# A change to a kernel

A Trainium2 kernel in Tile. Each change is traced through the code before it is run; then its result is given, and at the end why.

## The inputs

From the reference program:

~~~python
D_MODEL = 2048
BATCH = 1
SEQ = 512
DEPTH = 1
DEC_BATCH = 8
DEC_SEQ = 1
PAST_LEN = 2048
PAGE_SIZE = 128
N_HEADS = 8
N_KV_HEADS = 2
HEAD_DIM = 128
Q_PER_KV = N_HEADS // N_KV_HEADS
ATTN_WIDTH = N_HEADS * HEAD_DIM
KV_WIDTH = N_KV_HEADS * HEAD_DIM
IDX_HEADS = 16
IDX_DIM = 128
TOPK_MAX = 256
Q_BLOCK = 128
GMLP_WIDTH = 1024
GMLP_GROUPS = 8
GMLP_GROUP_DIM = GMLP_WIDTH // GMLP_GROUPS
CHUNK = 128
RMS_EPS = 1e-6
LN_EPS = 1e-5
SPLIT_SIZES = (ATTN_WIDTH, KV_WIDTH, KV_WIDTH, IDX_HEADS * IDX_DIM, IDX_HEADS, IDX_DIM, ATTN_WIDTH,
               GMLP_WIDTH, GMLP_WIDTH, GMLP_WIDTH, D_MODEL, D_MODEL)
IN_WIDTH = sum(SPLIT_SIZES)
kernel_name = "dsa_gmlp_gated_hybrid_step"
_first_inputs = setup_inputs
_narrow_inputs = setup_inputs
~~~

The reference program's inputs, by name, type and shape:

~~~text
x_prompt: float32 [1, 512, 2048]
x_sample: float32 [8, 1, 2048]
cache_k: float32 [1, 160, 128, 2, 128]
cache_v: float32 [1, 160, 128, 2, 128]
cache_k_idx: float32 [1, 160, 128, 128]
page_table: int32 [8, 16]
norm_in_g: float32 [1, 2048]
w_in: float32 [1, 2048, 11920]
w_proj_a: float32 [1, 1024, 2048]
w_proj_b: float32 [1, 1024, 2048]
w_out: float32 [1, 2048, 2048]
ln_g: float32 [1, 1024]
ln_b: float32 [1, 1024]
w_spatial: float32 [1, 8, 128, 128]
b_spatial: float32 [1, 8, 128]
norm_f_g: float32 [2048]
~~~

## The kernel

This version passes the check below. Parts that the changes do not touch are left out, as marked.

~~~python
from concourse import mybir
import concourse.bass as bass
import concourse.tile as tile
from concourse.masks import make_identity
from concourse._compat import with_exitstack
F32 = mybir.dt.float32
F32R = mybir.dt.float32r
I32 = mybir.dt.int32
U32 = mybir.dt.uint32
AF = mybir.ActivationFunctionType
ALU = mybir.AluOpType
AX = mybir.AxisListType
P = 128
D = 2048
NS = 8
S = 512
T = NS + S
HALF = T // 2
KT = D // P
NB = S // P
HD = 128
NIH = 16
GW = 1024
PAST = 2048
NPAGE = 16
TOPS = 256
TOPP = 128
C_Q, C_K, C_V, C_QI, C_WI, C_KI = 0, 1024, 1280, 1536, 3584, 3600
C_ZA, C_U, C_VB, C_ZB, C_GA, C_GB = 3728, 4752, 5776, 6800, 7824, 9872
SCALE = HD ** -0.5
WSCALE = (NIH ** -0.5) * (HD ** -0.5)
NEG = -1.0e30
GONE = -3.0e38
SLOTS = 37
LOOK = 2
GA_AHEAD = 4
NQI = T - P
DVE_SHARE = 0.9
DVE_MOST = 6000.0
def pos(c):
    return (c - 1) % NB
def off(c):
    return NS + P * pos(c)
@with_exitstack
def kernel_body(
    ctx, tc, x_prompt, x_sample, cache_k, cache_v, cache_k_idx, page_table, norm_in_g, w_in,
    w_proj_a, w_proj_b, w_out, ln_g, ln_b, w_spatial, b_spatial, norm_f_g,
    y_prompt, y_sample, new_k_p, new_v_p, new_ki_p, new_k_s, new_v_s, new_ki_s, new_gv_s,
):
    nc = tc.nc
    V = {"dve": 0.0, "credit": 0.0}
    class Counted:
        def __getattr__(self, name):
            f = getattr(nc.vector, name)
            def g(out, *a, **k):
# ... lines 56 to 58 left out
                if name in ("match_replace", "max_index"):
                    n = a[0].shape[-1] if name == "match_replace" else a[1].shape[-1]
                    n = max(n, out.shape[-1])
                elif name in ("max", "bn_stats", "tensor_reduce"):
                    src = k.get("in_", a[0] if a else None)
                    n = 1
                    for d in src.shape[1:]:
                        n *= d
                V["dve"] += 66 + n * (0.6 if name in ("tensor_scalar", "tensor_copy") else 1.042)
                return f(out, *a, **k)
            return g
    vec = Counted()
    const = ctx.enter_context(tc.tile_pool(name="const", bufs=1))
    hpool = ctx.enter_context(tc.tile_pool(name="hpool", bufs=1))
    wraw = ctx.enter_context(tc.tile_pool(name="wraw", bufs=3))
    wspl = ctx.enter_context(tc.tile_pool(name="wspl", bufs=LOOK + 1))
    pools = {}
    dram = ctx.enter_context(tc.tile_pool(name="scratch", bufs=1, space=bass.MemoryType.DRAM))
    psm = ctx.enter_context(tc.tile_pool(name="psm", bufs=2, space=bass.MemoryType.PSUM))
    pss = ctx.enter_context(tc.tile_pool(name="pss", bufs=4, space=bass.MemoryType.PSUM))
    ctx.enter_context(tc.manual_schedule())
    xp = x_prompt[0]
    xs = x_sample.rearrange("b o d -> (b o) d")
    yp = y_prompt[0]
    ys = y_sample.rearrange("b o d -> (b o) d")
    w_in2 = w_in[0]
    def TT(name, shape=(P, T), dt=F32):
        return pools["t"].tile(list(shape), dt, tag="t", name=name)
    def SB(name, shape=(P, 512)):
        return pss.tile(list(shape), F32, tag="s", name=name)
    def f32(ap):
        return ap.bitcast(F32)
    def mm3(out, ah, al, bh, bl, start, stop):
        nc.tensor.matmul(out, lhsT=ah, rhs=bh, start=start, stop=False)
        nc.tensor.matmul(out, lhsT=ah, rhs=bl, start=False, stop=False)
        nc.tensor.matmul(out, lhsT=al, rhs=bh, start=False, stop=stop)
    def sub(out, a, b):
        vec.tensor_tensor(out, a, b, op=ALU.subtract)
    def add(out, a, b):
        vec.tensor_tensor(out, a, b, op=ALU.add)
    def mul(out, a, b):
        vec.tensor_tensor(out, a, b, op=ALU.mult)
    def hilo(hi, lo, src):
        nc.scalar.activation(hi, src, AF.Copy)
        sub(lo, src, f32(hi))
    def halves(t):
        return t.rearrange("p (a n) -> p a n", a=2)
    ident = const.tile([P, P], F32, name="ident")
    make_identity(nc, ident)
    cbias = const.tile([P, P], F32, name="cbias")
    nc.gpsimd.memset(cbias, 0.0)
    nc.gpsimd.affine_select(out=cbias, in_=cbias, compare_op=ALU.is_ge, fill=NEG, base=0,
                            pattern=[[-1, P]], channel_multiplier=1)
    gT = const.tile([P, KT], F32, name="gT")
    newt = const.tile([P, 16], F32, name="newt")
    def rsqrt(r, v):
        n, w = v.shape
        nc.scalar.activation(r, v, AF.Sqrt)
        vec.reciprocal(r, r)
        t = newt[:n, :w]
        if w == 1:
            vec.scalar_tensor_tensor(t, r, v, r, op0=ALU.mult, op1=ALU.mult)
        else:
            mul(t, r, r)
            mul(t, t, v)
        vec.tensor_scalar(t, t, -0.5, 1.5, op0=ALU.mult, op1=ALU.add)
        mul(r, r, t)
    groups = []
    def group(ap, col, nk, rhs, evacs, cuts=((0, HALF), (HALF, T))):
        groups.append((ap, col, nk, rhs, evacs, cuts))
    hT_hi = hpool.tile([P, KT, T], F32R, name="hT_hi")
    hT_lo = hpool.tile([P, KT, T], F32R, name="hT_lo")
    def rhs_h(k):
        return hT_hi[:, k, :], hT_lo[:, k, :]
    raws = []
    chunks = []
    raw_tiles = {}
    spl_tiles = {}
    state = {"raw": 0, "ps": None}
    def build():
        for ap, col, nk, rhs, evacs, cuts in groups:
            r0 = len(raws)
            for kc in range(nk // 8):
                raws.append((ap, col, kc))
            for u in range(2):
                for kc in range(nk // 8):
                    chunks.append(dict(raw=r0 + kc, u=u, kc=kc, first=kc == 0, last=kc == nk // 8 - 1,
                                       free=u == 1, rhs=rhs, evac=evacs[u], cuts=cuts))
    def load_raw(halved=False):
        r = state["raw"]
        if r >= len(raws):
            return
        ap, col, kc = raws[r]
        t = wraw.tile([P, 8, 256], F32, name="raw")
        src = ap[kc * 1024:(kc + 1) * 1024, col:col + 256].rearrange("(k p) c -> p k c", p=P)
        for c0, c1 in ((0, P), (P, 2 * P)) if halved else ((0, 2 * P),):
            nc.sync.dma_start(t[:, :, c0:c1], src[:, :, c0:c1])
        raw_tiles[r] = t
        state["raw"] = r + 1
    def split(i):
        if i >= len(chunks):
            return
        ch = chunks[i]
        src = raw_tiles[ch["raw"]][:, :, ch["u"] * P:(ch["u"] + 1) * P]
        hi = wspl.tile([P, 8, P], F32R, name="whi")
        lo = wspl.tile([P, 8, P], F32R, name="wlo")
        for k in range(0, 8, 2 if i == 0 else 8):
            e = k + (2 if i == 0 else 8)
            hilo(hi[:, k:e], lo[:, k:e], src[:, k:e])
        spl_tiles[i] = (hi, lo)
        if ch["free"]:
            del raw_tiles[ch["raw"]]
            load_raw()
    def main_chunk(i, hook=None):
        ch = chunks[i]
        if ch["first"]:
            state["ps"] = psm.tile([P, 2, 512], F32, name="pm")
        ps = state["ps"]
        hi, lo = spl_tiles.pop(i)
        for k in range(8):
            kt = ch["kc"] * 8 + k
            if hook is not None:
                hook(kt)
            rh, rl = ch["rhs"](kt)
            for j, (w, a) in enumerate(((hi, rh), (hi, rl), (lo, rh))):
                for h, (t0, t1) in enumerate(ch["cuts"]):
                    nc.tensor.matmul(ps[:, h, :t1 - t0], lhsT=w[:, k, :], rhs=a[:, t0:t1],
                                     start=(ch["first"] and k == 0 and j == 0),
                                     stop=(ch["last"] and k == 7 and j == 2))
        return ps
    jobs, back = [], []
    def start(gen):
        jobs.append(gen)
    qsi = const.tile([P, NS, NIH], F32, name="qsi")
    qs = const.tile([P, NS, 8], F32, name="qs")
    zs = const.tile([P, 8, NS], F32, name="zs")
    wrow = const.tile([P, NB, NIH], F32, name="wrow")
    wrow_s = const.tile([NS, NIH], F32, name="wrow_s")
    kiTs = const.tile([P, NS], F32, name="kiTs")
    row = const.tile([NS, PAST + 1], F32, name="row")
    idxu = const.tile([NS, TOPS], U32, name="idxu")
    ridx = const.tile([P, 2, NS], I32, name="ridx")
    newm = const.tile([P, 2, NS], I32, name="newm")
    pt8 = const.tile([NS, NPAGE], I32, name="pt8")
    kidx_ix = const.tile([P, NS, 4], I32, name="kidx_ix")
    wsd = dram.tile([1, NS * NIH], F32, name="wsd")
    srd = dram.tile([NS, PAST], F32, name="srd")
    kd = dram.tile([NS, 256], F32, name="kd")
    vd = dram.tile([NS, 256], F32, name="vd")
    mixd = dram.tile([KT, P, T], F32, name="mixd")
    evacs_of = {}
    ob, oa = {}, {}
    def lz(name, *a):
        return lambda ps: evacs_of[name](*a)(ps)
    for j in range(0, 16, 2):
        group(w_in2, C_QI + j * P, KT, rhs_h, [lz("evac_qi", j), lz("evac_qi", j + 1)], ((0, NQI),))
    for kind, col in (("k", C_K), ("v", C_V)):
        group(w_in2, col, KT, rhs_h, [lz("evac_kv", kind, 0), lz("evac_kv", kind, 1)])
    for j in range(0, 8, 2):
        group(w_in2, C_VB + j * P, KT, rhs_h, [lz("evac_vb", j), lz("evac_vb", j + 1)])
    for j4 in (0, 4):
        for j in (j4, j4 + 2):
            group(w_in2, C_U + j * P, KT, rhs_h, [lz("evac_u", j), lz("evac_u", j + 1)])
        for j in (j4, j4 + 2):
            group(w_in2, C_ZB + j * P, KT, rhs_h, [lz("evac_zb", j), lz("evac_zb", j + 1)])
    for j in range(0, 16, 2):
        group(w_in2, C_GB + j * P, KT, rhs_h, [lz("evac_g", ("b", j)), lz("evac_g", ("b", j + 1))])
        group(w_proj_b[0], j * P, 8, lambda k: ob[k], [lz("evac_yb", j), lz("evac_yb", j + 1)])
    for j in range(0, 8, 2):
        group(w_in2, C_Q + j * P, KT, rhs_h, [lz("evac_q", j), lz("evac_q", j + 1)])
    for j in range(0, 8, 2):
        group(w_in2, C_ZA + j * P, KT, rhs_h, [lz("evac_za", j), lz("evac_za", j + 1)])
    ga = [(w_in2, C_GA + j * P, KT, rhs_h, [lz("evac_ga", j), lz("evac_ga", j + 1)]) for j in range(0, 16, 2)]
    ya = [(w_proj_a[0], j * P, 8, lambda k: oa[k], [lz("evac_ya", j), lz("evac_ya", j + 1)]) for j in range(0, 16, 2)]
    n = GA_AHEAD // 2
    order = ga[:n]
    for j in range(8):
        order.append(ya[j]) if j + n >= 8 else order.extend([ya[j], ga[j + n]])
    for g in order:
        group(*g)
    for j in range(0, 16, 2):
        group(w_out[0], j * P, KT, rhs_h, [lz("evac_out", j), lz("evac_out", j + 1)])
    build()
    sqw = const.tile([1, 1], F32, name="sqw")
    nc.scalar.activation(sqw, ident[:1, :1], AF.Sqrt)
    p0_cm = tc.tile_pool(name="rows", bufs=1)
    p0 = p0_cm.__enter__()
    xw = {}
    xst = p0.tile([NS, D], F32, name="xst")
    nc.sync.dma_start(xst, xs)
    for c in (1, 2, 3):
        xw[c] = p0.tile([P, D], F32, name=f"xw{c}")
        nc.sync.dma_start(xw[c], xp[c * P:(c + 1) * P])
        if c == 1:
            g16 = const.tile([KT, P], F32, name="g16")
            nc.sync.dma_start(g16, norm_in_g[0].rearrange("(k p) -> k p", p=P))
    load_raw(halved=True)
    load_raw()
    ptT = const.tile([NPAGE, NS], I32, name="ptT")
    nc.sync.dma_start(ptT, page_table.rearrange("b g -> g b"))
    nc.sync.dma_start(pt8, page_table)
    g16T = SB("g16T")
    nc.tensor.transpose(g16T[:, :KT], g16, ident[:KT, :KT])
    def kidx_rows_of():
        rhs9 = const.tile([NPAGE, NS + 1], F32, name="rhs9")
# ... lines 264 to 266 left out
        E16 = const.tile([NPAGE, P], F32, name="E16")
# ... lines 268 to 272 left out
        pcol = const.tile([P, 1], F32, name="pcol")
        nc.gpsimd.iota(pcol, pattern=[[0, 1]], base=0, channel_multiplier=1,
                       allow_small_or_imprecise_dtypes=True)
        q4 = const.tile([P, 4], F32, name="q4")
# ... lines 277 to 279 left out
        ps = SB("pgp")
        nc.tensor.matmul(ps[:, :NS + 1], lhsT=E16, rhs=rhs9, start=True, stop=True)
        yield
        seg4 = const.tile([P, 1], F32, name="seg4")
        vec.tensor_scalar(seg4, ps[:, NS:NS + 1], -32.0, None, op0=ALU.mult)
        vec.scalar_tensor_tensor(seg4, pcol, 4.0, seg4, op0=ALU.mult, op1=ALU.add)
        pg32 = const.tile([P, NS], F32, name="pg32")
        vec.tensor_scalar(pg32, ps[:, :NS], 32.0, seg4[:, 0:1], op0=ALU.mult, op1=ALU.add)
        vec.tensor_tensor(kidx_ix, pg32.unsqueeze(2).to_broadcast([P, NS, 4]),
                          q4.unsqueeze(1).to_broadcast([P, NS, 4]), op=ALU.add)
    ss = const.tile([P, 5, 2], F32, name="ss")
    rstd = const.tile([P, 5], F32, name="rstd")
    var = const.tile([P, 5], F32, name="var")
    junk = p0.tile([P, D], F32, name="junk")
    def square_sum(x, n, out):
        nc.scalar.activation(junk[:n], x, AF.Square, accum_out=out)
    def finish_stats(c, n, s):
        vec.tensor_scalar(var[:n, c:c + 1], s, 1.0 / D, 1e-6, op0=ALU.mult, op1=ALU.add)
        rsqrt(rstd[:n, c:c + 1], var[:n, c:c + 1])
    def row_tile(c, q):
        return xw[c][:, q * 512:(q + 1) * 512]
    def h_cols(ps, c0, c1, k):
        nc.scalar.activation(hT_hi[:, k, c0:c1], ps, AF.Copy, scale=gT[:, k:k + 1])
        vec.scalar_tensor_tensor(hT_lo[:, k, c0:c1], ps, gT[:, k:k + 1], f32(hT_hi[:, k, c0:c1]),
                                 op0=ALU.mult, op1=ALU.subtract)
    square_sum(xst, NS, ss[:NS, 4, 0:1])
    finish_stats(4, NS, ss[:NS, 4, 0:1])
    vec.tensor_scalar(xst, xst, rstd[:NS, 4:5], None, op0=ALU.mult)
    psx = SB("xsT", (P, KT, NS))
    for k in range(KT):
        nc.tensor.transpose(psx[:, k, :], xst[:, k * P:(k + 1) * P], ident[:NS, :NS])
    for c in (1, 2, 3):
        square_sum(xw[c], P, ss[:, c, 0:1])
        finish_stats(c, P, ss[:, c, 0:1])
        if c == 1:
            nc.scalar.activation(gT, g16T[:, :KT], AF.Copy)
        for q in range(4):
            vec.tensor_scalar(row_tile(c, q), row_tile(c, q), rstd[:, c:c + 1], None, op0=ALU.mult)
        if c == 1:
            xsg = const.tile([P, KT, NS], F32, name="xsg")
            mul(xsg, psx, gT.unsqueeze(2).to_broadcast([P, KT, NS]))
            hilo(hT_hi[:, :, 0:NS], hT_lo[:, :, 0:NS], xsg)
    def h_tile(k):
        if k >= KT:
            return
        ps = SB("xT")
        for c in (1, 2, 3):
            nc.tensor.transpose(ps[:, pos(c) * P:(pos(c) + 1) * P], xw[c][:, k * P:(k + 1) * P], ident)
        h_cols(ps[:, :3 * P], off(1), off(0), k)
    def first_block():
        x0 = [TT("x0", (P, 512)) for _ in range(4)]
        for q in range(4):
            nc.sync.dma_start(x0[q], xp[0:P, q * 512:(q + 1) * 512])
        yield
        jk = TT("jk", (P, 512))
        s4 = const.tile([P, 4], F32, name="s4")
        for q in range(4):
            nc.scalar.activation(jk, x0[q], AF.Square, accum_out=s4[:, q:q + 1])
        vec.tensor_reduce(ss[:, 0, 0:1], in_=s4, axis=AX.X, op=ALU.add)
        finish_stats(0, P, ss[:, 0, 0:1])
        for q in range(4):
            vec.tensor_scalar(x0[q], x0[q], rstd[:, 0:1], None, op0=ALU.mult)
        yield
        for k0 in range(0, KT, 4):
            ps = SB("x0T")
            for k in range(4):
                nc.tensor.transpose(ps[:, k * P:(k + 1) * P], x0[k0 // 4][:, k * P:(k + 1) * P], ident)
            yield
            for k in range(4):
                h_cols(ps[:, k * P:(k + 1) * P], off(0), T, k0 + k)
        start(wiki())
    wk_raw = []
    def load_wiki():
        for j in range(6):
            n = min(3, KT - 3 * j)
            t = TT("wkr", (P, n, 144))
            nc.sync.dma_start(t, w_in2[j * 384:j * 384 + n * P, C_WI:C_WI + 144].rearrange(
                "(k p) c -> p k c", p=P))
            wk_raw.append(t)
    def wiki():
# ... lines 360 to 365 left out
        yield
        def window(off):
            ps = SB("wkp")
            for k in range(KT):
                hi, lo = wk[k // 3]
                mm3(ps[:, :144], hT_hi[:, k, off:off + P], hT_lo[:, k, off:off + P],
                    hi[:, k % 3, :], lo[:, k % 3, :], k == 0, k == KT - 1)
            return ps
        kirow = TT("kirow", (P, NB, HD))
        kisr = TT("kisr", (NS, HD))
        def evac(c, ps):
            nc.scalar.activation(wrow[:, c, :], ps[:, :NIH], AF.Copy, scale=WSCALE)
            vec.tensor_copy(kirow[:, c, :], ps[:, NIH:144])
        p1, p2 = window(off(1)), window(off(2))
# ... lines 380 to 388 left out
        pt = SB("kiT")
# ... lines 390 to 403 left out
    qix = {}
    def evac_qi(h):
        def f(ps):
            hi, lo = TT("qih", (P, NQI), F32R), TT("qil", (P, NQI), F32R)
            hilo(hi, lo, ps[:, 0, :NQI])
            nc.scalar.activation(qsi[:, :, h], ps[:, 0, :NS], AF.Copy)
            qix[h] = (hi, lo)
        return f
# ... lines 412 to 441 left out
    def prompt_top():
        for b in (1, 2, 3):
            add(acc[b][:, P * b:], acc[b][:, P * b:], cbias)
        top = const.tile([P, NB, 8], F32, name="top")
        for _ in range(TOPP // 8):
            for b in (3, 2, 1):
                vec.max(top[:, b, :], acc[b])
                vec.match_replace(acc[b], top[:, b, :], acc[b], GONE)
                yield
        for b in (1, 2, 3):
            vec.tensor_scalar(acc[b], acc[b], GONE, NEG, op0=ALU.not_equal, op1=ALU.mult)
# ... lines 453 to 455 left out
    def gather_kidx(i):
        if i >= len(pieces):
            return
        b, q = pieces[i]
        t = TT("kg", (P, 512))
        nc.gpsimd.indirect_dma_start(
            out=t, out_offset=None, in_=kidx_rows,
            in_offset=bass.IndirectOffsetOnAxis(ap=kidx_ix[:, b, q:q + 1], axis=0))
        kg[i] = t
# ... lines 465 to 526 left out
    def sample_top():
        tops = const.tile([NS, 8], F32, name="tops")
        for r in range(TOPS // 8):
            ix = idxu[:, r * 8:(r + 1) * 8]
            for op in range(3):
                if op == 0:
                    vec.max(tops, row)
                elif op == 1:
                    vec.max_index(ix, tops, row)
                else:
                    vec.match_replace(row, tops, row, GONE)
                yield
        dl = const.tile([NS, NPAGE], F32, name="dl")
        io = const.tile([NS, NPAGE], F32, name="io")
        nc.gpsimd.iota(io, pattern=[[1, NPAGE]], base=0, channel_multiplier=0,
                       allow_small_or_imprecise_dtypes=True)
        dd = const.tile([NS, NPAGE], F32, name="dd")
        vec.tensor_copy(dl, pt8)
        sub(dl, dl, io)
        vec.tensor_scalar(dl, dl, 128.0, None, op0=ALU.mult)
        vec.tensor_copy(dd, dl)
        sub(dd[:, 1:], dl[:, 1:], dl[:, :NPAGE - 1])
        idf = TT("idf", (NS, TOPS))
        new = TT("new", (NS, TOPS))
        rf = TT("rf", (NS, TOPS))
        hot = TT("hot", (NS, TOPS))
        vec.tensor_copy(idf, idxu)
        vec.tensor_scalar(new, idf, float(PAST) - 0.5, None, op0=ALU.is_gt)
        vec.tensor_scalar(idf, idf, float(PAST - 1), None, op0=ALU.min)
        yield
        for j in range(NPAGE):
            vec.tensor_scalar(hot, idf, 128.0 * j - 0.5, dd[:, j:j + 1], op0=ALU.is_gt, op1=ALU.mult)
            add(rf, idf if j == 0 else rf, hot)
            if j % 4 == 3:
                yield
        start(sample_rows(rf, new))
    def sample_rows(rf, new):
        pt = SB("ridp", (P, 4, NS))
        for hh in range(2):
            nc.tensor.transpose(pt[:, hh, :], rf[:, hh * P:(hh + 1) * P], ident[:NS, :NS])
            nc.tensor.transpose(pt[:, 2 + hh, :], new[:, hh * P:(hh + 1) * P], ident[:NS, :NS])
        yield
        vec.tensor_copy(ridx, pt[:, 0:2, :])
        vec.tensor_copy(newm, pt[:, 2:4, :])
        V["ridx"] = True
    kf, vrows = {}, {}
    kvs = {"k": const.tile([NS, 2, HD], F32, name="krow_s"), "v": const.tile([NS, 2, HD], F32, name="vrow_s")}
    def evac_kv(kind, j):
        def f(ps):
            t = TT("kvf", (P, T))
            nc.scalar.activation(halves(t), ps[:, :, :HALF], AF.Copy)
            if kind == "k":
                kf[j] = t
            start(kv_rows(kind, j, t))
        return f
    def kv_rows(kind, j, t):
        pt = SB("kvp")
        for c in range(NB):
            nc.tensor.transpose(pt[:, c * P:(c + 1) * P], t[:, off(c):off(c) + P], ident)
        yield
        r = TT("kvr", (P, NB, HD))
        vec.tensor_copy(r, pt.rearrange("p (c d) -> p c d", c=NB))
        out = (new_k_p if kind == "k" else new_v_p)[0, 0, :, j, :]
# ... lines 590 to 592 left out
        p2 = SB("kvs")
# ... lines 594 to 599 left out
    G = {}
    def gmlp_setup():
# ... lines 602 to 628 left out
        ones = const.tile([1, P], F32, name="ones1")
# ... lines 630 to 634 left out
        G["w00"] = const.tile([P, 8], F32, name="w00")
        vec.tensor_copy(G["w00"], p0[:, :8])
    vr, vsr = {}, [None, None]
    stats = const.tile([P, NB, 8, 6], F32, name="stats")
    stats_s = const.tile([NS, 8, 6], F32, name="stats_s")
    mv = const.tile([P, 5, 2], F32, name="mv")
    lrs = const.tile([P, 5], F32, name="lrs")
    vnTs = const.tile([P, 8, NS], F32, name="vnTs")
    pre, tz = {}, {}
    def evac_vb(g):
        def f(ps):
            t = TT("vbf", (P, T))
            nc.scalar.activation(halves(t), ps[:, :, :HALF], AF.Gelu)
            start(vb_rows(g, t))
        return f
    def vb_rows(g, t):
        pt = SB("vbp")
        for c in range(NB):
            nc.tensor.transpose(pt[:, c * P:(c + 1) * P], t[:, off(c):off(c) + P], ident)
        p2 = SB("vbs")
        nc.tensor.transpose(p2[:NS, :P], t[:, :NS], ident)
        yield
        if g % 4 == 0:
            vsr[g // 4] = TT("vsr", (NS, 512))
        vr[g] = TT("vr", (P, NB, P))
        nc.scalar.activation(vr[g], pt.rearrange("p (c d) -> p c d", c=NB), AF.Copy)
        sl = vsr[g // 4][:, (g % 4) * P:(g % 4 + 1) * P]
        vec.tensor_copy(sl, p2[:NS, :P])
        for c in range(NB):
            vec.bn_stats(stats[:, c, g, :], vr[g][:, c, :])
        vec.bn_stats(stats_s[:, g, :], sl)
        if g == 7:
            yield
            for c in range(NB):
                vec.bn_aggr(mv[:, c, :], stats[:, c, :, :])
            nc.gpsimd.memset(mv[:, 4, :], 1.0)
            vec.bn_aggr(mv[:NS, 4, :], stats_s)
            vec.tensor_scalar(var, mv[:, :, 1], 1e-5, None, op0=ALU.add)
            rsqrt(lrs, var)
            yield
            for a in range(2):
                vec.tensor_scalar(vsr[a], vsr[a], mv[:NS, 4, 0:1], lrs[:NS, 4:5],
                                        op0=ALU.subtract, op1=ALU.mult)
                mul(vsr[a], vsr[a], G["lng"][a][:NS])
                add(vsr[a], vsr[a], G["lnb"][a][:NS])
                nc.gpsimd.dma_start(new_gv_s[0, :, 0, a * 512:(a + 1) * 512], vsr[a])
            p3 = SB("vnTp", (P, 8, NS))
            for k in range(8):
                nc.tensor.transpose(p3[:, k, :], vsr[k // 4][:, (k % 4) * P:(k % 4 + 1) * P], ident[:NS, :NS])
            yield
            vec.tensor_copy(vnTs, p3)
            for k in range(8):
                for c in range(NB):
                    vec.tensor_scalar(vr[k][:, c, :], vr[k][:, c, :], mv[:, c, 0:1], lrs[:, c:c + 1],
                                            op0=ALU.subtract, op1=ALU.mult)
                gsl = slice((k % 4) * P, (k % 4 + 1) * P)
                mul(vr[k], vr[k], G["lng"][k // 4][:, gsl].unsqueeze(1).to_broadcast([P, NB, P]))
                add(vr[k], vr[k], G["lnb"][k // 4][:, gsl].unsqueeze(1).to_broadcast([P, NB, P]))
                G["vn"] = k + 1
                if k % 2 == 1:
                    yield
    def evac_u(g):
        def f(ps):
            t = TT("uf", (P, T))
            nc.scalar.activation(halves(t), ps[:, :, :HALF], AF.Gelu)
            pre[g] = t
            start(mixing(g))
        return f
    def mixing(g):
        while G.get("vn", 0) <= g or "w00" not in G:
            yield
        wT = G["wT"][g // 4][:, g % 4, :]
        pt = SB("mxp")
        for c in range(NB):
            nc.tensor.matmul(pt[:, pos(c) * P:(pos(c) + 1) * P], lhsT=vr[g][:, c, :], rhs=wT, start=True, stop=True)
        yield
        bs = G["bs"][g // 4][:, (g % 4) * P:(g % 4 + 1) * P]
        m = TT("mx", (P, T))
        vec.tensor_tensor(m[:, NS:].rearrange("p (c t) -> p c t", c=NB),
                                pt.rearrange("p (c t) -> p c t", c=NB),
                                bs.unsqueeze(1).to_broadcast([P, NB, P]), op=ALU.add)
        vec.tensor_scalar(m[:, :NS], vnTs[:, g, :], G["w00"][:, g:g + 1], bs[:, 0:1],
                                op0=ALU.mult, op1=ALU.add)
        mul(pre[g], pre[g], m)
        G[("pre", g)] = True
    def evac_zb(g):
        def f(ps):
            t = TT("zf", (P, T))
            nc.scalar.activation(halves(t), ps[:, :, :HALF], AF.Silu)
            tz[g] = t
            start(gate_b(g))
        return f
    def gate_b(g):
        while ("pre", g) not in G:
            yield
        t = tz.pop(g)
        mul(t, t, pre.pop(g))
        ob[g] = (TT("obh", (P, T), F32R), TT("obl", (P, T), F32R))
        hilo(ob[g][0], ob[g][1], t)
    sig = {}
    def evac_g(key):
        def f(ps):
            t = TT("sg", (P, T))
            nc.scalar.activation(halves(t), ps[:, :, :HALF], AF.Sigmoid)
            sig[key] = t
        return f
    def evac_yb(d):
        def f(ps):
            t = TT("yb", (P, T))
            vec.tensor_tensor(halves(t), ps[:, :, :HALF], halves(sig.pop(("b", d))), op=ALU.mult)
            nc.gpsimd.dma_start(mixd[d], t)
        return f
    oT = {}
    kv_cur = {}
    def kv_split(kv):
        kh, kl = TT("kTh", (P, S), F32R), TT("kTl", (P, S), F32R)
        hilo(kh[:, :P], kl[:, :P], kf[kv][:, off(0):])
        hilo(kh[:, P:], kl[:, P:], kf[kv][:, off(1):off(0)])
        vh, vl = TT("vh", (P, NB, HD), F32R), TT("vl", (P, NB, HD), F32R)
        hilo(vh, vl, vrows[kv])
        kv_cur[kv] = (kh, kl, vh, vl)
    def evac_q(h):
        def f(ps):
            if h % 4 == 0:
                kv_split(h // 4)
            hi, lo = TT("qh", (P, T), F32R), TT("ql", (P, T), F32R)
            nc.scalar.activation(halves(hi), ps[:, :, :HALF], AF.Copy, scale=SCALE)
            vec.scalar_tensor_tensor(halves(lo), ps[:, :, :HALF], SCALE, f32(halves(hi)),
                                           op0=ALU.mult, op1=ALU.subtract)
            vec.tensor_scalar(qs[:, :, h], ps[:, 0, :NS], SCALE, None, op0=ALU.mult)
            start(attend(h, hi, lo))
            if h == 7:
                start(sample_attend())
        return f
    def attend(h, qh, ql):
        kh, kl, vh, vl = kv_cur[h // 4]
        sA, sB, sC = SB("sA"), SB("sB"), SB("sC")
        at = {3: sA[:, :512], 2: sB[:, :384], 1: sC[:, :256], 0: sB[:, 384:512]}
# ... lines 773 to 779 left out
        mx = const.tile([P, 4], F32, name="mx4", bufs=2)
        sm = const.tile([P, 4], F32, name="sm4", bufs=2)
# ... lines 782 to 812 left out
    def evac_za(h):
        def f(ps):
            t = TT("za", (P, T))
            nc.scalar.activation(halves(t), ps[:, :, :HALF], AF.Silu)
            start(gate_a(h, t))
        return f
    def gate_a(h, t):
        while h not in oT:
            yield
        vec.tensor_copy(zs[:, h, :], t[:, :NS])
        mul(t[:, NS:], t[:, NS:], oT.pop(h))
        oa[h] = (TT("oah", (P, T), F32R), TT("oal", (P, T), F32R))
        hilo(oa[h][0][:, NS:], oa[h][1][:, NS:], t[:, NS:])
        V["za"] = V.get("za", 0) + 1
    krows = cache_k[0].rearrange("n s k d -> (n s) (k d)")
    vrows_c = cache_v[0].rearrange("n s k d -> (n s) (k d)")
    def sample_attend():
# ... lines 830 to 833 left out
        def gather(kind, b):
            t = TT(kind + "g", (P, 2, 256))
            for hh in range(2):
                nc.gpsimd.indirect_dma_start(
                    out=t[:, hh, :], out_offset=None, in_=krows if kind == "k" else vrows_c,
                    in_offset=bass.IndirectOffsetOnAxis(ap=ridx[:, hh, b:b + 1], axis=0))
            got[kind, b] = t
            if b % 2 == 0:
                u = TT(kind + "n", (P, 2, 256))
                nc.gpsimd.dma_start(u, (kd if kind == "k" else vd)[b:b + 2].rearrange(
                    "b c -> (b c)").partition_broadcast(P))
                bc[kind, b] = u
        def fixed(kind, b):
            t = got.pop((kind, b))
            vec.copy_predicated(t, newm[:, :, b:b + 1].to_broadcast([P, 2, 256]),
                                      bc[kind, b - b % 2][:, b % 2, :].unsqueeze(1).to_broadcast([P, 2, 256]))
            return t
# ... lines 851 to 886 left out
        pt = SB("srP")
# ... lines 888 to 890 left out
        m = const.tile([64, 1], F32, name="sm_m")
        l = const.tile([64, 1], F32, name="sm_l")
        pr = TT("sprob", (64, 256))
        vec.tensor_reduce(m, in_=pt[:64, :256], axis=AX.X, op=ALU.max)
# ... lines 895 to 898 left out
        p2 = SB("spT", (P, 2, 64))
# ... lines 900 to 924 left out
    def load_part(d):
        if d < KT:
            part[d] = TT("part", (P, T))
            nc.gpsimd.dma_start(part[d], mixd[d])
    def evac_ga(d):
        f0 = evac_g(("a", d))
        def f(ps):
            f0(ps)
            if d == 2:
                load_part(0)
                load_part(1)
            if d == KT - 1:
                start(mix_split())
        return f
    def evac_ya(d):
        def f(ps):
            t = TT("mixt", (P, T))
            vec.tensor_tensor(halves(t), ps[:, :, :HALF], halves(sig.pop(("a", d))), op=ALU.mult)
            add(t, t, part.pop(d))
            mix[d] = t
            load_part(d + 2)
        return f
    def mix_split():
        d = 0
        while d < KT:
            n = 0
            while d in mix and n < 4:
                hilo(hT_hi[:, d, :], hT_lo[:, d, :], mix.pop(d))
                d += 1
                n += 1
            if d < KT:
                yield
        yield from load_x()
    xr = {}
    def load_x():
        for q in range(4):
            xr["g", q] = TT("gf", (P, 512))
            nc.gpsimd.dma_start(xr["g", q], norm_f_g[q * 512:(q + 1) * 512].partition_broadcast(P))
            for c in range(NB):
                xr[c, q] = TT("xr", (P, 512))
                nc.gpsimd.dma_start(xr[c, q], xp[c * P:(c + 1) * P, q * 512:(q + 1) * 512])
            xr[4, q] = TT("xrs", (NS, 512))
            nc.gpsimd.dma_start(xr[4, q], xs[:, q * 512:(q + 1) * 512])
            if q % 2 == 1:
                yield
    fss = const.tile([P, 5, KT], F32, name="fss")
    nc.gpsimd.memset(fss, 0.0)
    def evac_out(d):
        def f(ps):
            t = TT("of", (P, T))
            nc.scalar.activation(halves(t), ps[:, :, :HALF], AF.Copy)
            start(out_rows(d, t))
        return f
    def out_rows(d, t):
        pt = SB("outp")
        for c in range(NB):
            nc.tensor.transpose(pt[:, c * P:(c + 1) * P], t[:, off(c):off(c) + P], ident)
        p2 = SB("outs")
        nc.tensor.transpose(p2[:NS, :P], t[:, :NS], ident)
        yield
        q, o = d // 4, (d % 4) * P
        junk = TT("junk6", (P, P))
        for c in range(5):
            n = P if c < 4 else NS
            x = xr[c, q][:, o:o + P]
            add(x, x, pt[:, c * P:(c + 1) * P] if c < 4 else p2[:NS, :P])
            nc.scalar.activation(junk[:n], x, AF.Square, accum_out=fss[:n, c, d:d + 1])
            nc.gpsimd.tensor_tensor(x, x, xr["g", q][:n, o:o + P], op=ALU.mult)
    def finish():
        r = const.tile([P, 5], F32, name="frs")
        vec.tensor_reduce(var, in_=fss, axis=AX.X, op=ALU.add)
        vec.tensor_scalar(var, var, 1.0 / D, 1e-6, op0=ALU.mult, op1=ALU.add)
        rsqrt(r, var)
        i = 0
        for c in range(5):
            n = P if c < 4 else NS
            for q in range(4):
                x = xr[c, q]
                if i % 3 == 1:
                    nc.scalar.activation(x, x, AF.Copy, scale=r[:n, c:c + 1])
                else:
                    vec.tensor_scalar(x, x, r[:n, c:c + 1], None, op0=ALU.mult)
                dst = yp[c * P:(c + 1) * P] if c < 4 else ys
                (nc.sync if i % 2 == 0 else nc.scalar).dma_start(dst[:, q * 512:(q + 1) * 512], x)
                i += 1
    evacs_of.update(evac_qi=evac_qi, evac_kv=evac_kv, evac_vb=evac_vb, evac_u=evac_u, evac_zb=evac_zb, evac_g=evac_g, evac_yb=evac_yb, evac_q=evac_q, evac_za=evac_za, evac_ga=evac_ga, evac_ya=evac_ya, evac_out=evac_out)
    load_raw()
    for i in range(LOOK):
        split(i)
    h_tile(0)
    h_tile(1)
    pending = []
    def slot_ns(i):
        return 24 * sum((t1 - t0) / 2.4 + 2.8 for t0, t1 in chunks[i]["cuts"])
    for i in range(len(chunks)):
        split(i + LOOK)
        for f, ps in pending:
            f(ps)
        pending = []
        ps = main_chunk(i, (lambda kt: h_tile(kt + 2)) if i < 2 else None)
        if chunks[i]["last"]:
            pending.append((chunks[i]["evac"], ps))
        if i == 1:
            p0_cm.__exit__(None, None, None)
            tpool = ctx.enter_context(tc.tile_pool(name="tpool", bufs=SLOTS))
            pools["t"] = tpool
            load_wiki()
            start(first_block())
# ... lines 1033 to 1039 left out
        V["dve"] = 0.0
        while back and V["credit"] > 0:
            if next(back[0], 0) == 0:
                back.pop(0)
            V["credit"] -= V["dve"]
            V["dve"] = 0.0
    for f, ps in pending:
        f(ps)
    while jobs:
        for j in list(jobs):
            if next(j, 0) == 0:
                jobs.remove(j)
    finish()
_INS = ["x_prompt", "x_sample", "cache_k", "cache_v", "cache_k_idx", "page_table", "norm_in_g", "w_in",
        "w_proj_a", "w_proj_b", "w_out", "ln_g", "ln_b", "w_spatial", "b_spatial", "norm_f_g"]
_OUTS = [(1, 512, 2048), (8, 1, 2048), (1, 1, 512, 2, 128), (1, 1, 512, 2, 128), (1, 1, 512, 128),
         (1, 8, 1, 2, 128), (1, 8, 1, 2, 128), (1, 8, 1, 128), (1, 8, 1, 1024)]
def kernel(**inputs):
# ... lines 1058 to 1064 left out
    for name in _INS:
        a = _np.ascontiguousarray(inputs[name])
        arrays[f"in_{name}_dram"] = a
        args.append(nc.dram_tensor(f"in_{name}_dram", a.shape, _mybir.dt.from_np(a.dtype), kind="ExternalInput").ap())
    for i, shape in enumerate(_OUTS):
        args.append(nc.dram_tensor(f"out_{i}_dram", shape, _mybir.dt.float32, kind="ExternalOutput").ap())
    with _tile.TileContext(nc) as tc:
        kernel_body(tc, *args)
    r = _run(nc, [arrays], core_ids=[0])
    return tuple(r.results[0][f"out_{i}_dram"] for i in range(len(_OUTS)))
~~~

## The check

Each version is built for the chip and then run in the instruction-level simulator with its race detector on. The run must end, and the outputs must be finite and agree with the reference within bounds. A version can fail by a data race, a semaphore race, a deadlock, NaN or inf, wrong values, a read of memory that it has not written, or a refusal by the build. The simulator fills memory that was never written with NaN and refuses most reads of bytes that still belong to an earlier tile. Tile gives a tile its slot at its first write; tiles of one tag take their slots in the order in which the code first writes them, while other ready work may be reordered; a deadlock over slots is found when the kernel is built. The race detector takes semaphore waits and drains, with what follows from them, as order. Queue order serves between TensorE's matmuls and transposes, except in the row-tile case below; on another engine it does not order a compute instruction's write after an earlier compute instruction's read, whatever the distance. It also counts as data races, when nothing orders them, two engines on one PSUM bank and 32-partition quadrant, reads included; two matmuls from different row tiles of one tiling mode into one bank and quadrant; and two Pool instructions in which different Q7 cores both read or both write the same 16 partitions, the cores being counted from each operand's start partition. A wait on an engine's compute instruction covers its earlier compute instructions. Most reads of SBUF or PSUM bytes last written under another tensor's name are refused, padding included.

## Change 1, to the kernel above

~~~diff
--- before.py
+++ after.py
@@ -31,10 +31,12 @@
 WSCALE = (NIH ** -0.5) * (HD ** -0.5)
 NEG = -1.0e30
 GONE = -3.0e38
-SLOTS = 37
+SLOTS = 33
 LOOK = 2
 GA_AHEAD = 4
 NQI = T - P
+TAIL = ((0, NS + 2 * P, 0, 0), (NS + 2 * P, NS + 3 * P, 1, 0), (NS + 3 * P, T, 1, P))
+TAIL_C = ((4, 1, 2), (3,), (0,))
 DVE_SHARE = 0.9
 DVE_MOST = 6000.0
 def pos(c):
@@ -71,7 +73,7 @@
     const = ctx.enter_context(tc.tile_pool(name="const", bufs=1))
     hpool = ctx.enter_context(tc.tile_pool(name="hpool", bufs=1))
     wraw = ctx.enter_context(tc.tile_pool(name="wraw", bufs=3))
-    wspl = ctx.enter_context(tc.tile_pool(name="wspl", bufs=LOOK + 1))
+    wspl = ctx.enter_context(tc.tile_pool(name="wspl", bufs=4))
     pools = {}
     dram = ctx.enter_context(tc.tile_pool(name="scratch", bufs=1, space=bass.MemoryType.DRAM))
     psm = ctx.enter_context(tc.tile_pool(name="psm", bufs=2, space=bass.MemoryType.PSUM))
@@ -124,8 +126,8 @@
         vec.tensor_scalar(t, t, -0.5, 1.5, op0=ALU.mult, op1=ALU.add)
         mul(r, r, t)
     groups = []
-    def group(ap, col, nk, rhs, evacs, cuts=((0, HALF), (HALF, T))):
-        groups.append((ap, col, nk, rhs, evacs, cuts))
+    def group(ap, col, nk, rhs, evacs, cuts=((0, HALF, 0, 0), (HALF, T, 1, 0)), tail=None):
+        groups.append((ap, col, nk, rhs, evacs, cuts, tail))
     hT_hi = hpool.tile([P, KT, T], F32R, name="hT_hi")
     hT_lo = hpool.tile([P, KT, T], F32R, name="hT_lo")
     def rhs_h(k):
@@ -136,14 +138,17 @@
     spl_tiles = {}
     state = {"raw": 0, "ps": None}
     def build():
-        for ap, col, nk, rhs, evacs, cuts in groups:
-            r0 = len(raws)
-            for kc in range(nk // 8):
+        for ap, col, nk, rhs, evacs, cuts, tail in groups:
+            r0, n = len(raws), nk // 8
+            for kc in range(n):
                 raws.append((ap, col, kc))
-            for u in range(2):
-                for kc in range(nk // 8):
-                    chunks.append(dict(raw=r0 + kc, u=u, kc=kc, first=kc == 0, last=kc == nk // 8 - 1,
-                                       free=u == 1, rhs=rhs, evac=evacs[u], cuts=cuts))
+            passes = [(None, cuts)] if tail is None else [(ci, (c,)) for ci, c in enumerate(tail)]
+            for ci, cs in passes:
+                for u in range(2):
+                    for kc in range(n):
+                        chunks.append(dict(
+                            raw=r0 + kc, u=u, kc=kc, first=kc == 0, last=kc == n - 1, rhs=rhs, cuts=cs,
+                            new=not ci, final=ci is None or ci == len(passes) - 1, ci=ci, evac=evacs[u]))
     def load_raw(halved=False):
         r = state["raw"]
         if r >= len(raws):
@@ -156,33 +161,35 @@
         raw_tiles[r] = t
         state["raw"] = r + 1
     def split(i):
-        if i >= len(chunks):
+        if i >= len(chunks) or not chunks[i]["new"]:
             return
         ch = chunks[i]
         src = raw_tiles[ch["raw"]][:, :, ch["u"] * P:(ch["u"] + 1) * P]
         hi = wspl.tile([P, 8, P], F32R, name="whi")
         lo = wspl.tile([P, 8, P], F32R, name="wlo")
-        for k in range(0, 8, 2 if i == 0 else 8):
-            e = k + (2 if i == 0 else 8)
+        for k in range(0, 8, 4 if i == 0 else 8):
+            e = k + (4 if i == 0 else 8)
             hilo(hi[:, k:e], lo[:, k:e], src[:, k:e])
-        spl_tiles[i] = (hi, lo)
-        if ch["free"]:
+        spl_tiles[ch["raw"], ch["u"]] = (hi, lo)
+        if ch["u"] == 1:
             del raw_tiles[ch["raw"]]
             load_raw()
     def main_chunk(i, hook=None):
         ch = chunks[i]
-        if ch["first"]:
-            state["ps"] = psm.tile([P, 2, 512], F32, name="pm")
-        ps = state["ps"]
-        hi, lo = spl_tiles.pop(i)
+        if ch["first"] and ch["new"]:
+            state["ps", ch["u"]] = psm.tile([P, 2, 512], F32, name="pm")
+        ps = state["ps", ch["u"]]
+        hi, lo = spl_tiles[ch["raw"], ch["u"]]
+        if ch["final"]:
+            del spl_tiles[ch["raw"], ch["u"]]
         for k in range(8):
             kt = ch["kc"] * 8 + k
             if hook is not None:
                 hook(kt)
             rh, rl = ch["rhs"](kt)
             for j, (w, a) in enumerate(((hi, rh), (hi, rl), (lo, rh))):
-                for h, (t0, t1) in enumerate(ch["cuts"]):
-                    nc.tensor.matmul(ps[:, h, :t1 - t0], lhsT=w[:, k, :], rhs=a[:, t0:t1],
+                for t0, t1, bank, o in ch["cuts"]:
+                    nc.tensor.matmul(ps[:, bank, o:o + t1 - t0], lhsT=w[:, k, :], rhs=a[:, t0:t1],
                                      start=(ch["first"] and k == 0 and j == 0),
                                      stop=(ch["last"] and k == 7 and j == 2))
         return ps
@@ -195,7 +202,9 @@
     wrow = const.tile([P, NB, NIH], F32, name="wrow")
     wrow_s = const.tile([NS, NIH], F32, name="wrow_s")
     kiTs = const.tile([P, NS], F32, name="kiTs")
-    row = const.tile([NS, PAST + 1], F32, name="row")
+    top_cm = tc.tile_pool(name="toppool", bufs=1, side="right")
+    toppool = top_cm.__enter__()
+    row = toppool.tile([NS, PAST + 1], F32, name="row")
     idxu = const.tile([NS, TOPS], U32, name="idxu")
     ridx = const.tile([P, 2, NS], I32, name="ridx")
     newm = const.tile([P, 2, NS], I32, name="newm")
@@ -209,9 +218,9 @@
     evacs_of = {}
     ob, oa = {}, {}
     def lz(name, *a):
-        return lambda ps: evacs_of[name](*a)(ps)
+        return lambda *b: evacs_of[name](*a)(*b)
     for j in range(0, 16, 2):
-        group(w_in2, C_QI + j * P, KT, rhs_h, [lz("evac_qi", j), lz("evac_qi", j + 1)], ((0, NQI),))
+        group(w_in2, C_QI + j * P, KT, rhs_h, [lz("evac_qi", j), lz("evac_qi", j + 1)], ((0, NQI, 0, 0),))
     for kind, col in (("k", C_K), ("v", C_V)):
         group(w_in2, col, KT, rhs_h, [lz("evac_kv", kind, 0), lz("evac_kv", kind, 1)])
     for j in range(0, 8, 2):
@@ -237,7 +246,8 @@
     for g in order:
         group(*g)
     for j in range(0, 16, 2):
-        group(w_out[0], j * P, KT, rhs_h, [lz("evac_out", j), lz("evac_out", j + 1)])
+        group(w_out[0], j * P, KT, rhs_h, [lz("evac_out", j), lz("evac_out", j + 1)],
+              tail=TAIL if j == 14 else None)
     build()
     sqw = const.tile([1, 1], F32, name="sqw")
     nc.scalar.activation(sqw, ident[:1, :1], AF.Sqrt)
@@ -248,7 +258,9 @@
     nc.sync.dma_start(xst, xs)
     for c in (1, 2, 3):
         xw[c] = p0.tile([P, D], F32, name=f"xw{c}")
-        nc.sync.dma_start(xw[c], xp[c * P:(c + 1) * P])
+        for a in range(2):
+            cols = slice(a * (D // 2), (a + 1) * (D // 2))
+            nc.sync.dma_start(xw[c][:, cols], xp[c * P:(c + 1) * P, cols])
         if c == 1:
             g16 = const.tile([KT, P], F32, name="g16")
             nc.sync.dma_start(g16, norm_in_g[0].rearrange("(k p) -> k p", p=P))
@@ -292,7 +304,9 @@
     var = const.tile([P, 5], F32, name="var")
     junk = p0.tile([P, D], F32, name="junk")
     def square_sum(x, n, out):
-        nc.scalar.activation(junk[:n], x, AF.Square, accum_out=out)
+        for a in range(2):
+            cols = slice(a * (D // 2), (a + 1) * (D // 2))
+            nc.scalar.activation(junk[:n, cols], x[:, cols], AF.Square, accum_out=out[:, a:a + 1])
     def finish_stats(c, n, s):
         vec.tensor_scalar(var[:n, c:c + 1], s, 1.0 / D, 1e-6, op0=ALU.mult, op1=ALU.add)
         rsqrt(rstd[:n, c:c + 1], var[:n, c:c + 1])
@@ -302,19 +316,21 @@
         nc.scalar.activation(hT_hi[:, k, c0:c1], ps, AF.Copy, scale=gT[:, k:k + 1])
         vec.scalar_tensor_tensor(hT_lo[:, k, c0:c1], ps, gT[:, k:k + 1], f32(hT_hi[:, k, c0:c1]),
                                  op0=ALU.mult, op1=ALU.subtract)
-    square_sum(xst, NS, ss[:NS, 4, 0:1])
+    square_sum(xst, NS, ss[:NS, 4, :])
+    add(ss[:NS, 4, 0:1], ss[:NS, 4, 0:1], ss[:NS, 4, 1:2])
     finish_stats(4, NS, ss[:NS, 4, 0:1])
     vec.tensor_scalar(xst, xst, rstd[:NS, 4:5], None, op0=ALU.mult)
     psx = SB("xsT", (P, KT, NS))
     for k in range(KT):
         nc.tensor.transpose(psx[:, k, :], xst[:, k * P:(k + 1) * P], ident[:NS, :NS])
     for c in (1, 2, 3):
-        square_sum(xw[c], P, ss[:, c, 0:1])
+        square_sum(xw[c], P, ss[:, c, :])
+        add(ss[:, c, 0:1], ss[:, c, 0:1], ss[:, c, 1:2])
         finish_stats(c, P, ss[:, c, 0:1])
         if c == 1:
             nc.scalar.activation(gT, g16T[:, :KT], AF.Copy)
-        for q in range(4):
-            vec.tensor_scalar(row_tile(c, q), row_tile(c, q), rstd[:, c:c + 1], None, op0=ALU.mult)
+        if c < 3:
+            vec.tensor_scalar(xw[c], xw[c], rstd[:, c:c + 1], None, op0=ALU.mult)
         if c == 1:
             xsg = const.tile([P, KT, NS], F32, name="xsg")
             mul(xsg, psx, gT.unsqueeze(2).to_broadcast([P, KT, NS]))
@@ -322,6 +338,8 @@
     def h_tile(k):
         if k >= KT:
             return
+        if k % 4 == 0:
+            vec.tensor_scalar(row_tile(3, k // 4), row_tile(3, k // 4), rstd[:, 3:4], None, op0=ALU.mult)
         ps = SB("xT")
         for c in (1, 2, 3):
             nc.tensor.transpose(ps[:, pos(c) * P:(pos(c) + 1) * P], xw[c][:, k * P:(k + 1) * P], ident)
@@ -559,6 +577,8 @@
             add(rf, idf if j == 0 else rf, hot)
             if j % 4 == 3:
                 yield
+        top_cm.__exit__(None, None, None)
+        pools["t2"] = ctx.enter_context(tc.tile_pool(name="tpool2", bufs=4, side="right"))
         start(sample_rows(rf, new))
     def sample_rows(rf, new):
         pt = SB("ridp", (P, 4, NS))
@@ -678,6 +698,7 @@
                 mul(vsr[a], vsr[a], G["lng"][a][:NS])
                 add(vsr[a], vsr[a], G["lnb"][a][:NS])
                 nc.gpsimd.dma_start(new_gv_s[0, :, 0, a * 512:(a + 1) * 512], vsr[a])
+            yield
             p3 = SB("vnTp", (P, 8, NS))
             for k in range(8):
                 nc.tensor.transpose(p3[:, k, :], vsr[k // 4][:, (k % 4) * P:(k % 4 + 1) * P], ident[:NS, :NS])
@@ -691,8 +712,7 @@
                 mul(vr[k], vr[k], G["lng"][k // 4][:, gsl].unsqueeze(1).to_broadcast([P, NB, P]))
                 add(vr[k], vr[k], G["lnb"][k // 4][:, gsl].unsqueeze(1).to_broadcast([P, NB, P]))
                 G["vn"] = k + 1
-                if k % 2 == 1:
-                    yield
+                yield
     def evac_u(g):
         def f(ps):
             t = TT("uf", (P, T))
@@ -938,7 +958,7 @@
         return f
     def evac_ya(d):
         def f(ps):
-            t = TT("mixt", (P, T))
+            t = (pools["t2"] if d >= KT - 4 else pools["t"]).tile([P, T], F32, tag="t", name="mixt")
             vec.tensor_tensor(halves(t), ps[:, :, :HALF], halves(sig.pop(("a", d))), op=ALU.mult)
             add(t, t, part.pop(d))
             mix[d] = t
@@ -957,6 +977,7 @@
         yield from load_x()
     xr = {}
     def load_x():
+        nc.scalar.activation(sqw, ident[:1, :1], AF.Sqrt)
         for q in range(4):
             xr["g", q] = TT("gf", (P, 512))
             nc.gpsimd.dma_start(xr["g", q], norm_f_g[q * 512:(q + 1) * 512].partition_broadcast(P))
@@ -970,60 +991,75 @@
     fss = const.tile([P, 5, KT], F32, name="fss")
     nc.gpsimd.memset(fss, 0.0)
     def evac_out(d):
-        def f(ps):
+        def f(ps, ci=None):
             t = TT("of", (P, T))
-            nc.scalar.activation(halves(t), ps[:, :, :HALF], AF.Copy)
-            start(out_rows(d, t))
+            if ci is None:
+                nc.scalar.activation(halves(t), ps[:, :, :HALF], AF.Copy)
+                start(out_rows(d, t, (0, 1, 2, 3, 4), 0))
+            else:
+                t0, t1, bank, o = TAIL[ci]
+                nc.scalar.activation(t[:, t0:t1], ps[:, bank, o:o + t1 - t0], AF.Copy)
+                start(out_rows(d, t, TAIL_C[ci], ci))
         return f
-    def out_rows(d, t):
+    def out_rows(d, t, cs, ci):
         pt = SB("outp")
-        for c in range(NB):
-            nc.tensor.transpose(pt[:, c * P:(c + 1) * P], t[:, off(c):off(c) + P], ident)
-        p2 = SB("outs")
-        nc.tensor.transpose(p2[:NS, :P], t[:, :NS], ident)
-        yield
+        for c in cs:
+            if c < 4:
+                nc.tensor.transpose(pt[:, c * P:(c + 1) * P], t[:, off(c):off(c) + P], ident)
+        if 4 in cs:
+            p2 = SB("outs")
+            nc.tensor.transpose(p2[:NS, :P], t[:, :NS], ident)
+        if d < KT - 1:
+            yield
         q, o = d // 4, (d % 4) * P
-        junk = TT("junk6", (P, P))
-        for c in range(5):
+        junk6 = TT("junk6", (P, P))
+        for c in cs:
             n = P if c < 4 else NS
             x = xr[c, q][:, o:o + P]
             add(x, x, pt[:, c * P:(c + 1) * P] if c < 4 else p2[:NS, :P])
-            nc.scalar.activation(junk[:n], x, AF.Square, accum_out=fss[:n, c, d:d + 1])
-            nc.gpsimd.tensor_tensor(x, x, xr["g", q][:n, o:o + P], op=ALU.mult)
-    def finish():
-        r = const.tile([P, 5], F32, name="frs")
-        vec.tensor_reduce(var, in_=fss, axis=AX.X, op=ALU.add)
-        vec.tensor_scalar(var, var, 1.0 / D, 1e-6, op0=ALU.mult, op1=ALU.add)
-        rsqrt(r, var)
-        i = 0
-        for c in range(5):
+            nc.scalar.activation(junk6[:n], x, AF.Square, accum_out=fss[:n, c, d:d + 1])
+            (vec if d == KT - 1 else nc.gpsimd).tensor_tensor(x, x, xr["g", q][:n, o:o + P], op=ALU.mult)
+        if d == KT - 1:
+            finish(cs, ci)
+    frs = const.tile([P, 5], F32, name="frs")
+    def finish(cs, ci):
+        for c in sorted(cs):
             n = P if c < 4 else NS
+            v, r = var[:n, c:c + 1], frs[:n, c:c + 1]
+            vec.tensor_reduce(v, in_=fss[:n, c, :], axis=AX.X, op=ALU.add)
+            vec.tensor_scalar(v, v, 1.0 / D, 1e-6, op0=ALU.mult, op1=ALU.add)
+            rsqrt(r, v)
+            dst = yp[c * P:(c + 1) * P] if c < 4 else ys
             for q in range(4):
                 x = xr[c, q]
-                if i % 3 == 1:
-                    nc.scalar.activation(x, x, AF.Copy, scale=r[:n, c:c + 1])
+                if q % 2 == 1:
+                    nc.scalar.activation(x, x, AF.Copy, scale=r)
                 else:
-                    vec.tensor_scalar(x, x, r[:n, c:c + 1], None, op0=ALU.mult)
-                dst = yp[c * P:(c + 1) * P] if c < 4 else ys
-                (nc.sync if i % 2 == 0 else nc.scalar).dma_start(dst[:, q * 512:(q + 1) * 512], x)
-                i += 1
+                    vec.tensor_scalar(x, x, r, None, op0=ALU.mult)
+                (nc.scalar if q % 2 == 1 and c == 0 else nc.sync).dma_start(dst[:, q * 512:(q + 1) * 512], x)
     evacs_of.update(evac_qi=evac_qi, evac_kv=evac_kv, evac_vb=evac_vb, evac_u=evac_u, evac_zb=evac_zb, evac_g=evac_g, evac_yb=evac_yb, evac_q=evac_q, evac_za=evac_za, evac_ga=evac_ga, evac_ya=evac_ya, evac_out=evac_out)
     load_raw()
-    for i in range(LOOK):
-        split(i)
     h_tile(0)
+    split(0)
     h_tile(1)
+    def hook(kt):
+        if kt == 3:
+            split(1)
+        if kt == 6:
+            split(2)
+        h_tile(kt + 2)
     pending = []
     def slot_ns(i):
-        return 24 * sum((t1 - t0) / 2.4 + 2.8 for t0, t1 in chunks[i]["cuts"])
+        return 24 * sum((t1 - t0) / 2.4 + 2.8 for t0, t1, _, _ in chunks[i]["cuts"])
     for i in range(len(chunks)):
-        split(i + LOOK)
-        for f, ps in pending:
-            f(ps)
+        if i:
+            split(i + LOOK)
+        for f, a in pending:
+            f(*a)
         pending = []
-        ps = main_chunk(i, (lambda kt: h_tile(kt + 2)) if i < 2 else None)
+        ps = main_chunk(i, hook if i < 2 else None)
         if chunks[i]["last"]:
-            pending.append((chunks[i]["evac"], ps))
+            pending.append((chunks[i]["evac"], (ps,) if chunks[i]["ci"] is None else (ps, chunks[i]["ci"])))
         if i == 1:
             p0_cm.__exit__(None, None, None)
             tpool = ctx.enter_context(tc.tile_pool(name="tpool", bufs=SLOTS))
@@ -1043,13 +1079,12 @@
                 back.pop(0)
             V["credit"] -= V["dve"]
             V["dve"] = 0.0
-    for f, ps in pending:
-        f(ps)
+    for f, a in pending:
+        f(*a)
     while jobs:
         for j in list(jobs):
             if next(j, 0) == 0:
                 jobs.remove(j)
-    finish()
 _INS = ["x_prompt", "x_sample", "cache_k", "cache_v", "cache_k_idx", "page_table", "norm_in_g", "w_in",
         "w_proj_a", "w_proj_b", "w_out", "ln_g", "ln_b", "w_spatial", "b_spatial", "norm_f_g"]
 _OUTS = [(1, 512, 2048), (8, 1, 2048), (1, 1, 512, 2, 128), (1, 1, 512, 2, 128), (1, 1, 512, 128),
~~~

### Trace

1. Hunks in order.
 - `SLOTS` 37→33; new `TAIL`, `TAIL_C`.
 - `wspl` bufs 3→4.
 - Cuts gain bank and column offset; `build` adds tail passes.
 - `split` and `main_chunk` key by (raw, u); PSUM tile kept per u.
 - `row` moves to right-side `toppool`.
 - Last `w_out` group uses the tail.
 - `xw` loads and `square_sum` go in halves; row 3 is scaled inside `h_tile`.
 - `top_cm` exits in `sample_top`; `tpool2` opens with 4 slots.
 - Extra yields in `vb_rows`.
 - `mixt` for d ≥ 12 comes from `tpool2`.
 - `load_x` adds a Sqrt.
 - `out_rows` and `finish` work per column block.
 - Start-up splits move into `hook`.

2. Space. A tag-t slot is 520·4 = 2080 B. Tpool changes by -4·2080 = -8320. `wspl` adds one slot in two tags of 8·128·4 = 4096 B: +8192. `row` is 2049·4 = 8196, padded 8224, and leaves const; later the right side holds 4·2080 = 8320, so +96. Net against the old peak is -32 B. During the rows phase `p0` takes 40960 B against 68640 for the later tpool, so that phase is smaller. No space refusal follows.

3. Halved statistics. `accum_out=out[:, a:a + 1]` writes `ss[:, c, 0]` and `ss[:, c, 1]`, then `add` reads both. Block 0 still reduces `s4` into column 0. Both halves of `xw` are written under the same name. For c = 3 the scaling is at k = 0, 4, 8, 12 and covers columns 512·(k//4) onward just before the transposes of k..k+3. Closed.

4. Start-up. `split(0)` comes before the loop. In chunk 0, kt = 3 emits `split(1)` and kt = 6 emits `split(2)`; chunk 1 has kt 8 to 15, so neither repeats. At i = 1 `split(3)` follows. Raw 0 is dropped only at `split(2)`, where u = 1. Every pair is written before its matmuls. `h_tile(kt+2)` stays two ahead.

5. Tail weights. Chunks of pass 0 are (u0,kc0), (u0,kc1), (u1,kc0), (u1,kc1), all with `new`; passes 1 and 2 return early from `split`. Four pairs remain until `final`, in 4 slots of each tag. They fit, and nothing else is split afterward.

6. Tail PSUM. Pass 0 uses bank 0, columns 0..263. Pass 1 uses bank 1, columns 0..127; pass 2 uses bank 1, columns 128..255. Could the pass 2 start spoil pass 1? The Trainium skill's PSUM page says `first_mm` clears bits over the bank, not data; pass 1 is complete by then, so its values survive. The ScalarE evacuation of pass 1 and the pass 2 matmuls share a bank of one tensor, which the dependency tracker orders. Two `pm` tiles make 4 banks and `pss` another 4.

7. Tail columns. Pass 0 writes t[:, 0:264]; it reads 0..7, off(1) = 8 and off(2) = 136. Pass 1 writes and reads 264..391, off(3). Pass 2 handles 392..519, off(0). `finish` for a block needs all 16 `fss` columns: d = 14 of the same pass is evacuated two chunks earlier, and its generator resumes before d = 15 starts. The tail evacuations with `ci` pass two arguments, which `lz` accepts. Values close.

8. `row` lifetime. Its last printed read is `match_replace` in round 31, before `top_cm.__exit__`. `mixt` covers all 520 columns through `halves(t)`, so no old row bytes are read. The pool key `t2` exists before d = 12, because attention needs `ridx`. The driving lines of these generators are partly left out and are not guessed at.

9. Slots in the old tag t near the end. Can 33 hold what is live? The order from `GA_AHEAD // 2 = 2` is ga0, ga1, ya0, ga2, ya1, ga3, ya2, ga4, ya3, ga5, ya4, ga6, ya5, ga7, ya6, ya7. Group g has d = 2g and 2g+1.
 First trips: after ga0 and ga1 four `sg` tiles are live; at `d == 2` `load_part` adds parts 0 and 1. Up to d = 13 each `evac_ya` adds a `mixt` and a part, and frees a `sg` and a part.
 Middle: after ya2, `mixt` 0..5 make 6, parts 2, `sg` 6..9 make 4 once ga4 is evacuated, plus the `oa` tiles. `oa` is `oah` and `oal` for 8 heads, 16 slots, all read by every ya group up to ya7. That gives 28.
 Last: after ya5, `mixt` 0..11 make 12, all from tpool since d < 12. Parts 12 and 13 make 2, `sg` 12 and 13 make 2, `oa` 16: total 32. Evacuating ga d = 14 writes one `sg`: 33. Evacuating ga d = 15 writes another: 34.

10. Can a slot be returned before that 34th first write? `mixt` tiles are last read by `hilo(hT_hi[:, d, :], ..., mix.pop(d))` in `mix_split`, started in `evac_ga` by `if d == KT - 1: start(mix_split())`, after `f0(ps)` has written `sg` 15. `sg` 12 and part 12 are last read by `evac_ya(12)`, later. `oa` is last read by ya7 matmuls, later. So all 33 holders have their last use after the blocked write. The write is a ScalarE activation, and the `hilo` that would release a `mixt` starts with a ScalarE activation further along. `tpool2` helps only d = 12..15, which come after this point, so its four slots do not lower this count. The old 37 had three to spare.

11. Escape tested: might ready work pass the blocked write? The `hilo` writes `hT_hi`, which already has its place, and the ga d = 15 matmuls precede it, so a free scheduler could advance it. The body, however, is under `tc.manual_schedule()`, which suggests that the written order is kept. In that order the slot is never released. How that mode treats a blocked write is the main doubt.

12. Remaining. The final DVE multiply on x and `xr["g", q]` is SBUF only, legal. `load_x` needs 24 slots after mixes and `oa` are released. The yields in `vb_rows` only delay `G["vn"]`, for which `mixing` polls.

13. Weighing. The arithmetic, PSUM and naming checks close. The one fault found is the 34th tag-t tile against 33 slots, met at evacuation of `evac_ga(15)` in code order. The forecast is a slot deadlock found at the build, with some doubt over reordering.

Verdict before the run: it deadlocks (chance of passing: 35 in 100).

### Result

The version deadlocked.

~~~text
DeadlockException: Deadlock detected!
Tile raw_14242 (needed by I-14243, InstDMACopy from kernel.py::160) is waiting for a slot of tag 'raw' (without tag= or offset=, a tile's tag is its name) of pool 'wraw' (bufs=3); all of that tag's slots are held by raw_13956, raw_14016, raw_14125.
Tile sg_14179 (needed by I-14180, InstActivation from kernel.py::758) is waiting for a slot of tag 't' of pool 'tpool' (bufs=33); all of that tag's slots are held by mixt_12218, mixt_12278, mixt_12554, mixt_12614, mixt_12890, mixt_12950, mixt_13226, mixt_13286, mixt_13562, mixt_13622, mixt_13898, mixt_13958, oah_10722, oah_10919, oah_11086, oah_11217, oah_11387, oah_11522, oah_11637, oah_11752, oal_10723, oal_10920, oal_11087, oal_11218, oal_11388, oal_11523, oal_11638, oal_11753, part_13901, part_13961, sg_13734, sg_13843, sg_14070.
Tile pm_14249 (needed by I-14250, InstMatmult from kernel.py::192) is waiting for a slot of tag 'pm' (without tag= or offset=, a tile's tag is its name) of pool 'psm' (bufs=2); all of that tag's slots are held by pm_14072, pm_14181.
If the tiles on a line above must be live at the same time, raise bufs= for their tag or give some of them another tag.
  line 1106, in kernel: with _tile.TileContext(nc) as tc:
~~~

## Trying a fix

Step 9 found this fault: sg_14179, from evac_ga(15), waits behind twelve mixt, sixteen oah/oal, two part and three sg tiles in 33 slots. The raw_14242 and pm_14249 lines follow. A repair must take mixt tiles out of tpool before that write; tpool2 holds only d >= 12, too late.

~~~diff
--- before.py
+++ after.py
@@ -959,5 +959,5 @@
     def evac_ya(d):
         def f(ps):
-            t = (pools["t2"] if d >= KT - 4 else pools["t"]).tile([P, T], F32, tag="t", name="mixt")
+            t = (pools["t2"] if KT - 8 <= d < KT - 4 else pools["t"]).tile([P, T], F32, tag="t", name="mixt")
             vec.tensor_tensor(halves(t), ps[:, :, :HALF], halves(sig.pop(("a", d))), op=ALU.mult)
             add(t, t, part.pop(d))
~~~

With mixt 8 to 11 in tpool2, sg 15 is the 30th live tile of tpool: 8 mixt, 16 oa, 2 part, 4 sg. Mixt 12 makes 27, since `mix_split` has split mixt 0 to 3 by then, and each evac_ya frees one sg and one part. Tpool2 receives exactly four tiles, and no pool grows. It should exist before ya0, since the sample attention likely needs ridx. The main risk is a fault in the tail passes or finish that the deadlock hid, whose driving lines are left out. Chance of passing: 83 in 100.

The patched version passed the check.

The run confirms that the build no longer deadlocks and that the tail passes and `finish` pass the check; the patched version was not run on a chip. The patch cures the fault. `tpool2` now serves d = 8 to 11 instead of 12 to 15, and 33 slots stay. "A repair must take mixt tiles out of tpool" is too strong: one more slot would also meet the count, if space allowed, which was not tried. That `ridx` precedes ya0 was a guess at left-out lines.

## Why change 1 failed

Before the change, `SLOTS = 37` covered the 34 tiles live at `evac_ga(15)` and left three to spare. `tpool2` can relieve that write only with tiles that are already live there, or by taking the blocked tile itself.

On a chip. The build stops while the instructions are being ordered, so no program exists and nothing reaches a chip.

The trace in hindsight. The forecast was right. Steps 9 and 10 decided it and hold: the first gives the count at the peak write, the second shows that no slot returns before it and that `tpool2` does not help at that point.

Step 11 left open whether the `hilo` could pass the blocked write; the deadlock settles that it did not. Step 8 rested partly on left-out driving lines for `t2` existing by d = 12. The patched version uses `t2` from d = 8 and builds, so the pool exists by then.

To carry over. When a change cuts a tag's slots and moves some of its tiles to another pool, count the tiles of the old pool that are live at the peak write and compare the count with the slots that remain. A moved tile lowers that count only if it is live at that write.
